# A change to a kernel

A Trainium2 kernel in raw Bass. Each change is traced through the code before it is run; then its result is given, and at the end why.

## The inputs

From the reference program:

~~~python
D_MODEL = 1024
BATCH = 1
SEQ = 256
DEPTH = 2
GRID_W = 64
NA_HEADS = 8
NA_HEAD_DIM = 64
NA_WIDTH = NA_HEADS * NA_HEAD_DIM
NA_WIN_ROWS = 8
NA_WIN_COLS = 16
NA_COL_BLOCK = NA_WIN_COLS
NA_KEY_COL_BLOCK = 2 * NA_WIN_COLS
DIFF_HEADS = 4
DIFF_HEAD_DIM = 64
DIFF_QK_WIDTH = DIFF_HEADS * 2 * DIFF_HEAD_DIM
DIFF_V_WIDTH = DIFF_HEADS * 2 * DIFF_HEAD_DIM
MLA_HEADS = 8
MLA_NOPE_DIM = 64
MLA_ROPE_DIM = 32
MLA_V_DIM = 64
MLA_Q_RANK = 384
MLA_KV_RANK = 256
MLA_WIDTH = MLA_HEADS * MLA_V_DIM
N_BRANCH = 3
BRANCH_WIDTH = 512
D_IN = 3 * NA_WIDTH + 2 * DIFF_QK_WIDTH + DIFF_V_WIDTH + MLA_Q_RANK + MLA_KV_RANK + MLA_ROPE_DIM + N_BRANCH * D_MODEL
D_FF = -(-8 * D_MODEL // (3 * 256)) * 256
ROPE_THETA = 500000.0
DIFF_ROT_DIM = DIFF_HEAD_DIM // 4
Q_BLOCK = 128
DN_ALPHA = (2 * DEPTH) ** 0.25
DN_BETA = (8 * DEPTH) ** -0.25
LN_EPS = 1e-5
RMS_EPS = 1e-6
CHUNK = 128
N_HEADS = 8
N_KV_HEADS = 2
HEAD_DIM = 64
GQA_GROUP = N_HEADS // N_KV_HEADS
SG_HEADS = 8
CONV_W = 3
def setup_inputs(seed=0):
    out = dict(first_inputs(seed))
    for name, value in second_inputs(seed + 1).items():
        if name != "x":
            out[name + "_2"] = value
    return out
def setup_inputs(seed=0):
    import zlib
    import numpy as np
    out = dict(_drawn_inputs(seed))
    spreads = {}
    factors = {'b_gate': 8.0,
     'na_rpb': 8.0,
     'diff_subln_g': 8.0,
     'mla_q_norm_g': 8.0,
     'mla_kv_norm_g': 8.0,
     'w_mla_qb': 3.157,
     'k_norm_g_2': 2.686,
     'sg_norm_g_2': 3.865,
     'conv_b_2': 3.826}
    for name, (base, spread) in spreads.items():
        noise = np.random.default_rng([zlib.crc32(name.encode()), seed]).standard_normal(out[name].shape)
        drawn = base * np.exp(spread * noise) if base else spread * noise
        out[name] = __import__('jax').numpy.asarray(drawn.astype(out[name].dtype))
    for name, factor in factors.items():
        out[name] = (out[name] * factor).astype(out[name].dtype)
    return out
~~~

## The kernel

This version passes the check below. Parts that the changes do not touch are left out, as marked.

~~~python
from contextlib import ExitStack
from collections import defaultdict, namedtuple
from itertools import chain
import math
import concourse.bass as bass
from concourse import mybir
F32 = mybir.dt.float32
F32R = mybir.dt.float32r
BF16 = mybir.dt.bfloat16
ALU = mybir.AluOpType
ACT = mybir.ActivationFunctionType
AX = mybir.AxisListType
P = 128
S = 256
D = 1024
DEPTH = 2
RING = 3
SPLIT = 4
PIECE = 2048
# ... lines 20 to 23 left out
MLA_Q, MLA_KV, MLA_R = 384, 256, 32
MLA_COL = NA_W + DIFF_W
PROJ = MLA_COL + MLA_Q + MLA_KV + MLA_R
D_IN = PROJ + 3 * D
U2, VV2, O2 = 768, 1280, 1792
ALPHA = (2 * DEPTH) ** 0.25
LN_EPS, RMS_EPS = 1e-5, 1e-6
C = NA_W
WINDOWS = (0, 8, 24, 32)
SBUF = (
    ("raw", [P, RING, PIECE], F32), ("whi", [P, SPLIT, PIECE], F32R), ("wlo", [P, SPLIT, PIECE], F32R),
    ("x", [P, 2, D], F32), ("xT", [P, 8, 2, S], F32R),
    ("aTh", [P, 4, S], F32R), ("aTl", [P, 4, S], F32R), ("bTh", [P, 5, S], F32R), ("bTl", [P, 5, S], F32R),
    ("proj", [P, 2, PROJ], F32), ("gate", [P, 2, 2 * D], F32), ("vec", [P, 2 * D], F32),
    ("rpb", [P, 8, 2, S], F32), ("qk", [P, 2, 2 * S], F32), ("prob", [P, 4, 2, S], F32),
    ("probT", [P, 2, 2 * S], F32), ("ident", [P, P], F32),
    ("rope", [P, 2, 112], F32), ("half", [P, 16], F32), ("small", [P, 64], F32),
    ("bn", [P, 2, 2, 6], F32), ("mv", [P, 2, 2], F32), ("rs", [P, 8, 2], F32), ("ri", [P, 8, 2], F32),
# ... lines 42 to 48 stand in the diff
    "x_in", "x_in2", "par", "vec", "lay", "gate_b", "gate_b2", "ln_in", "stored",
    "init",
    "dve_step", "act_step", "pool_step",
    "moments", "rstd",
    "normed",
# ... lines 54 to 65 left out
Kernel = namedtuple("Kernel", "nc t out m s raws leads free size first after call bank halves seen")
# ... lines 67 to 69 left out
    def up(self, name, n=1):
        self[name] += n
        return self[name]
def ffn_names(b, L, lag):
    seq = [((b, L, "up", c), (PIECE, PIECE)) for c in range(lag)]
    for c in range(lag, NSTEP):
        seq += [((b, L, "up", c), (PIECE, PIECE)), ((b, L, "dn", c - lag), (PIECE,))]
    return seq + [((b, L, "dn", c), (PIECE,)) for c in range(NSTEP - lag, NSTEP)]
# ... lines 78 to 83 left out
    for L in range(DEPTH):
# ... lines 85 to 98 left out
    for L in range(DEPTH):
# ... lines 100 to 110 left out
    first, after, call, size = {}, {}, {}, []
# ... lines 112 to 130 left out
def sync_program(k):
    SP, t, m, s = k.nc.sync, k.t, k.m, k.s
    n = Count()
    def load_piece(src, kts, width, src2=None):
# ... lines 135 to 145 left out
        if i >= RING:
            SP.wait_ge(s.w_lo, i - RING + 1)
        for d, a in parts:
            SP.dma_start(d, a).then_inc(k.raws[slot], 16)
        n.up("piece")
    def load_lead(src):
        i = n["piece"]
        slot = i % RING
        dst = m.raw[:, slot, :].rearrange("p (k w) -> p k w", k=4)
        if i >= RING:
            SP.wait_ge(s.w_lo, i - RING + 1)
        SP.dma_start(dst[:, 0:2], src[:, 0:2]).then_inc(k.leads[slot], 16)
        for j in (2, 3):
            SP.dma_start(dst[:, j], src[:, j]).then_inc(k.raws[slot], 16)
        n.up("piece")
    def load_ffn(b, w_in, w_out, L):
# ... lines 162 to 167 left out
        def load_down(c):
            load_piece(wo[:, 2 * c:2 * c + 2, :], 2, D)
# ... lines 170 to 178 left out
    def load_parameters(L):
        for dst, src in ((m.pcol[:], t["pcol2"][L]), (m.sgw, t["sgw"][L]),
                         (m.brow, t["brow2"][L:L + 1, :].broadcast_to([P, 640]))):
            SP.dma_start(dst, src).then_inc(s.par, 16)
    def out_of_psum(name):
# ... lines 184 to 190 stand in the diff
        w1 = t["w_in"][L].rearrange("(k p) n -> p k n", p=P)
        def load_cols(c0, width):
            for kt in (0, 4):
                load_piece(w1[:, kt:kt + 4, c0:c0 + width], 4, width)
        def load_gates(i):
            for j in range(2):
                load_cols(PROJ + i * D + j * 512, 512)
        def load_branch(i):
# ... lines 199 to 205 stand in the diff
        for j in range(2 * (L == 0), 5):
            load_cols(j * 512, 512)
            if not L and j == 2:
                SP.dma_start(m.vec[:, 0:D], t["ln_g"][0:1, :].broadcast_to([P, D])).then_inc(s.vec, 16)
                SP.dma_start(m.vec[:, D:2 * D], t["ln_b"][0:1, :].broadcast_to([P, D])).then_inc(s.vec, 16)
        load_cols(MLA_COL, MLA_Q)
        out_of_psum((1, L, "n", 2))
        for w, k0 in enumerate(WINDOWS):
            for r in range(4):
                p0 = r % 2 * 64 + k0
                SP.dma_start(m.rpb[32 * r:32 * r + 32, 2 * w:2 * w + 2, :, P:S],
                             m.proj[p0:p0 + 32, r // 2, 1024:1536].rearrange("p (a b e) -> p a b e", a=2, b=2)).then_inc(s.windows_in, 16)
        load_cols(MLA_COL + MLA_Q, MLA_KV + MLA_R)
# ... lines 219 to 227 left out
        SP.dma_start(m.vec[:, 0:D], t["b_gate"][L:L + 1, 2 * D:3 * D].broadcast_to([P, D])).then_inc(s.gate_b2, 16)
# ... lines 229 to 237 left out
        SP.dma_start(m.vec[:, 0:D], t["ln1_g"][L:L + 1, :].broadcast_to([P, D])).then_inc(s.ln_in, 16)
        SP.dma_start(m.vec[:, D:2 * D], t["ln1_b"][L:L + 1, :].broadcast_to([P, D])).then_inc(s.ln_in, 16)
        if L + 1 == DEPTH:
            SP.wait_ge(s.merged, 4 * DEPTH)
            load_parameters(0)
        load_ffn(2, t["w_ffn_in"], t["w_ffn_out"], L)
        SP.wait_ge(s.normed, 8 * L + 8)
        SP.dma_start(m.vec[:, 0:D], t["ln_g"][L + 1:L + 2, :].broadcast_to([P, D])).then_inc(s.vec, 16)
        SP.dma_start(m.vec[:, D:2 * D], t["ln_b"][L + 1:L + 2, :].broadcast_to([P, D])).then_inc(s.vec, 16)
    for L in range(DEPTH):
# ... lines 248 to 258 left out
        if L + 1 < DEPTH:
            SP.wait_ge(s.conv_up, 2 * NSTEP * L + 2)
            load_parameters(L + 1)
    for th in range(2):
        for n4 in range(2):
            o = slice(n4 * 512, n4 * 512 + 512)
            SP.wait_ge(s.normed, 8 * DEPTH + 4 * DEPTH + 2 * th + n4 + 1)
            SP.dma_start(k.out[0].rearrange("(h p) c -> p h c", p=P)[:, th, o], m.x[:, th, o]).then_inc(s.stored, 16)
    SP.wait_ge(s.stored, 64)
def pool_program(k):
    PO, t, m, s = k.nc.gpsimd, k.t, k.m, k.s
    n = Count()
    def rsqrt(sem, dst, hv, mul, eps, out=None):
        PO.wait_ge(sem, n.up(sem.name))
        PO.tensor_scalar(dst, dst, mul, eps, ALU.mult, ALU.add).then_inc(s.pool_step, 1)
        PO.wait_ge(s.pool_step, n.up("step"))
        PO.tensor_tensor(dst, dst, hv, ALU.pow).then_inc(out or s.rstd, 1)
    def rsqrt_moment(th):
        PO.wait_ge(s.moments, n.up("moments"))
        dst = m.small[:, th:th + 1]
        PO.tensor_scalar(dst, m.mv[:, th, 1:2], 1.0, LN_EPS, ALU.mult, ALU.add).then_inc(s.pool_step, 1)
        PO.wait_ge(s.pool_step, n.up("step"))
        PO.tensor_tensor(dst, dst, m.half[:, 0:1], ALU.pow).then_inc(s.rstd, 1)
    def rows(o, w):
        return m.small[:, o:o + w], m.half[:, 0:w]
    PO.wait_ge(s.init, 1)
    for th in range(2):
        rsqrt_moment(th)
    def load_bias(L):
        PO.dma_start(m.rpb[:, :, :, 0:P], t["rpb"][L]).then_inc(s.lay, 16)
    def rope_tables(L):
        PO.wait_ge(s.par, 32 + 48 * (L + 1))
        if L:
            PO.wait_ge(s.rotated, 2 * DEPTH + 2 * L)
        else:
            PO.dma_start(m.cw, t["conv"][0]).then_inc(s.conv_w, 16)
        for i in range(2):
            gain = m.brow[:, i * 64:i * 64 + 64].rearrange("p (a z d) -> p a z d", a=2, z=2)
            for j in range(2):
                for th in range(2):
                    angle = m.rope[:, th, 48 + 32 * j:80 + 32 * j].rearrange("p (a d) -> p a d", a=2)
                    c0 = D + 768 + i * 128 + j * 64
                    o = PO.tensor_tensor(m.gate[:, th, c0:c0 + 64].rearrange("p (a z d) -> p a z d", a=2, z=2),
                                         spread(angle, [P, 2, 2, 16], 2), gain, ALU.mult)
        o.then_inc(s.tables, 1)
    PO.wait_ge(s.w_hi, 4)
    load_bias(0)
    for L in range(DEPTH):
        PO.dma_start(m.pcol[:, 0:6], t["pcol1"][L]).then_inc(s.lay, 16)
# ... lines 308 to 316 stand in the diff
            PO.wait_ge(s.negm, 24 * L + 8)
            load_bias(L + 1)
        for i in range(2):
# ... lines 320 to 322 left out
            if i and L + 1 == DEPTH:
                rsqrt(s.x_sq, *rows(0, 1), 1.0 / D, RMS_EPS, out=s.x_root)
            rsqrt_moment(1)
    for L in range(DEPTH):
        if L:
            rope_tables(L)
            rsqrt(s.x_sq, *rows(0, 1), 1.0 / D, RMS_EPS, out=s.x_root)
        rsqrt(s.x_sq, *rows(1, 1), 1.0 / D, RMS_EPS, out=s.x_root)
        rsqrt(s.qk_sq, *rows(52, 4), 1.0 / 64, RMS_EPS, out=s.qk_root)
        rsqrt(s.qk_sq, *rows(32, 16), 1.0, 64 * RMS_EPS, out=s.qk_root)
        rsqrt(s.vv_sq, *rows(8, 16), 1.0 / 64, RMS_EPS, out=s.vv_root)
        rsqrt(s.out_sq, *rows(26, 2), 1.0 / 512, RMS_EPS, out=s.out_root)
        rsqrt(s.out_sq, *rows(24, 2), 1.0 / 512, RMS_EPS, out=s.out_root)
        for th in range(2):
            rsqrt(s.x_sq, *rows(28 + th, 1), 1.0 / D, RMS_EPS, out=s.x_root)
        if L + 1 < DEPTH:
            PO.wait_ge(s.conv_sum, 2 * NSTEP * (L + 1))
            PO.dma_start(m.cw, t["conv"][L + 1]).then_inc(s.conv_w, 16)
def tensor_program(k):
# ... lines 342 to 344 left out
    def gemm(name, kts, outs, width, stat, first=True, last=True, toff=0, ths=(0, 1), parts=None, before=None):
        i0 = k.first[name]
        views = []
        for i, c in enumerate(kts):
            w = c * width * len(outs(0))
            views.append([x[:, (i0 + i) % SPLIT, 0:w].rearrange("p (k n w) -> p k n w", k=c, w=width)
                          for x in (m.whi, m.wlo)])
        for th in ths:
# ... lines 353 to 377 left out
    def by_features(name, before, first, joined=True):
# ... lines 379 to 414 left out
        for kt in range(4):
# ... lines 416 to 418 left out
    def turn_x(th, n4, ready=None, centred=False):
        if centred:
            n.up("normed")
            PE.wait_ge(s.centred, n.up("centred"))
        elif ready:
            bank, nth = k.bank[ready, th]
            PE.wait_ge(k.free[bank], nth)
        else:
            PE.wait_ge(s.normed, n.up("normed"))
        x_lo[th, n4] = turn_quarter(x_cols, th, n4)
    def x_ready(th, kt):
        if kt in (0, 4):
            PE.wait_ge(s.turn_lo, x_lo[th, kt // 4])
# ... lines 432 to 439 left out
    def half(name, th, kts, width, stat, toff=0, before=None, lead=False):
        i0, b = k.first[name], next_bank(name, th)
        o, kt = ps[:, b, 0:width], 0
        for i, count in enumerate(kts):
            hi, lo = [x[:, (i0 + i) % SPLIT, 0:count * width].rearrange("p (k w) -> p k w", k=count)
                      for x in (m.whi, m.wlo)]
            if th == 0:
                PE.wait_ge(s.lead_lo if lead else s.w_lo, i0 + i + 1)
# ... lines 448 to 469 left out
        k.seen[point] = (n["pieces"], len(k.halves))
    def out_of_psum(name):
        for th in range(2):
# ... lines 473 to 495 left out
        for th in range(2):
# ... lines 497 to 538 left out
        for kt in range(2):
# ... lines 540 to 546 left out
        for kt in range(2):
# ... lines 548 to 567 left out
        k.bank[name, th] = (b, used[b])
        return b
    PE.wait_ge(s.par, 32)
# ... lines 571 to 596 stand in the diff
        g0, h0 = n.up("groups", 4) - 4, n.up("heads", 8) - 8
        p0, m0 = n.up("probs", 8) - 8, n.up("pairs", 4) - 4
        steps = chain(cols("n", 2), cols("d", 0), cols("d", 1), chunk((1, L, "lq"), (4, 4), MLA_Q, xT),
                      chunk((1, L, "lkv"), (4, 4), MLA_KV + MLA_R, xT), cols("d", 2))
        fill = filler((1, L, "na"), steps, 2200)
# ... lines 602 to 624 left out
        g0, h0 = n.up("groups", 4) - 4, n.up("heads", 8) - 8
        m_na, p0, y0 = m0, n.up("probs", 4) - 4, 4 * L
        PE.wait_ge(s.rotated, 2 * L + 1)
        turn_pair(g0, 0, C, C + 512)
        for i, width in enumerate(cols("g", 0, 0)):
# ... lines 630 to 679 left out
        g0, h0 = n.up("groups", 8) - 8, n.up("heads", 8) - 8
        p0, m0 = n.up("probs", 8) - 8, n.up("pairs", 4) - 4
        def turn_latent(h):
            PE.wait_ge(s.qk_out, g0 + h)
            for j, c in enumerate((96 * h, 768 + 96 * h)):
                for th in range(2):
                    mm = PE.transpose(ps[0:96, 6, j * S + th * P:j * S + (th + 1) * P], m.proj[:, th, c:c + 96], m.ident[:])
            mm.then_inc(s.qk_turned, 1)
# ... lines 688 to 696 stand in the diff
                PE.wait_ge(s.exped, h0)
                turn_blocks(lambda kt, th: m.proj[:, th, C + 1024 + kt * P:C + 1024 + (kt + 1) * P], 4, 3)
        n.up("turn_lo", 4)
# ... lines 700 to 704 left out
        fill = filler((1, L, "ml"), chain(*steps), 1500)
# ... lines 706 to 764 left out
        for i, (j, th, before) in enumerate(((0, 0, merged_ready), (1, 0, None), (0, 1, merged_ready), (1, 1, w_turn))):
# ... lines 766 to 776 left out
        def up(c, ths=(0, 1), parts=None, before=None):
            gemm((1, L, "up", c), (4, 4), wide((0, 1), 2 * FC), 2 * FC, xT, ths=ths, parts=parts, before=before)
        def down(c, ths=(0, 1), before=None):
            gemm((1, L, "dn", c), (2,), narrow, 512, hidden_blocks(m, c), first=c == 0, last=c == NSTEP - 1, ths=ths,
                 before=before)
# ... lines 782 to 793 left out
        up(0, before=up_turn)
# ... lines 795 to 820 left out
    for L in range(DEPTH):
        def x_ready_turn(th, kt):
# ... lines 823 to 825 left out
        for i, (name, kts, width, th, before) in enumerate((("q", (4, 4), 512, 0, x_ready), ("k", (8,), 256, 0, x_ready_turn),
                                                            ("q", (4, 4), 512, 1, x_ready), ("k", (8,), 256, 1, None))):
# ... lines 828 to 831 left out
        g0, h0 = n.up("groups", 4) - 4, n.up("heads", 8) - 8
        p0, m0 = n.up("probs", 8) - 8, n.up("pairs", 4) - 4
# ... lines 834 to 843 left out
        for th in range(2):
# ... lines 845 to 888 left out
        for g in range(5):
# ... lines 890 to 894 left out
            if g < 4:
                PE.wait_ge(s.qk_out, g0 + g + 1)
                PE.wait_ge(s.exped, h0 + 2 * g)
                for th in range(2):
                    for j in range(2):
                        rows = slice(64 * j, 64 * j + 64)
# ... lines 901 to 935 left out
        for i, (j, th, before) in enumerate(((0, 0, outputs_ready), (1, 0, None), (0, 1, out_turn), (1, 1, None))):
# ... lines 937 to 954 left out
        def up(c, before=None):
            gemm((2, L, "up", c), (4, 4), wide((0, 1), 2 * FC), 2 * FC, xT, before=before)
# ... lines 957 to 967 left out
        def down(c, th, before=None):
            if not th:
                PE.wait_ge(s.h_lo, n.up("h_lo"))
            gemm((2, L, "dn", c), (2,), narrow, 512, aT, first=c == 0, last=c == NSTEP - 1, toff=c % 2 * 2, ths=(th,),
                 before=before)
# ... lines 973 to 992 left out
        up(0, before=up_turn)
# ... lines 994 to 998 left out
        for th in range(2):
# ... lines 1000 to 1004 left out
def scalar_program(k):
# ... lines 1006 to 1008 left out
    def split_to(pieces):
        while n["split"] < min(pieces, len(k.size)):
            i = n.up("split") - 1
            slot, w = i % RING, k.size[i]
            AC.wait_ge(k.raws[slot], 32 * (i // RING + 1))
            if i >= SPLIT:
                AC.wait_ge(s.w_used, i - SPLIT + 1)
            AC.activation(m.whi[:, i % SPLIT, 0:w], m.raw[:, slot, 0:w], ACT.Copy).then_inc(s.w_hi, 1)
    def split(times=1):
        split_to(n["split"] + times)
    def turn_hi_quarter(th, n4, scale=1.0):
        AC.wait_ge(s.turned, n.up("turned"))
        AC.activation(m.xTh[:, 4 * n4:4 * n4 + 4, th * P:(th + 1) * P],
                      ps[:, 4 + 2 * th + n4, :].rearrange("p (k s) -> p k s", k=4), ACT.Copy,
                      scale=scale).then_inc(s.turn_hi, 1)
    def turn_hi(th):
        for n4 in range(2):
            turn_hi_quarter(th, n4)
    def split_lead(h):
        i = n["split"]
        slot, o = i % RING, slice(h * PIECE // 2, (h + 1) * PIECE // 2)
        AC.wait_ge((k.raws if h else k.leads)[slot], (32 if h else 16) * (i // RING + 1))
        AC.activation(m.whi[:, i, o], m.raw[:, slot, o], ACT.Copy).then_inc(s.w_hi if h else s.lead_hi, 1)
        n.up("split", h)
    def turn_hi_scaled(th, n4):
        y = m.prob[:, 2 * th + n4].rearrange("p t (k s) -> p (t k) s", k=2)
        AC.wait_ge(s.turned, n.up("turned"))
        for kt in range(4):
            c = 4 * n4 + kt
            a = AC.activation(y[:, kt, :], ps[:, 4 + 2 * th + n4, kt * P:(kt + 1) * P], ACT.Identity,
                              bias=m.norm0[:, 8 + c:9 + c], scale=m.norm0[:, c:c + 1])
        a.then_inc(s.scaled, 1)
        AC.wait_ge(s.scaled, n.up("scaled"))
        AC.activation(m.xTh[:, 4 * n4:4 * n4 + 4, th * P:(th + 1) * P], y, ACT.Copy).then_inc(s.turn_hi, 1)
    def turn_hi_gains(th, n4, col):
        AC.wait_ge(s.turned, n.up("turned"))
        for kt in range(4):
            a = AC.activation(m.xTh[:, 4 * n4 + kt, th * P:(th + 1) * P], ps[:, 4 + 2 * th + n4, kt * P:(kt + 1) * P], ACT.Copy,
                              scale=m.pcol[:, col + 4 * n4 + kt:col + 4 * n4 + kt + 1])
# ... lines 1048 to 1053 left out
    def evict(name, th):
        L, kind = name[1:3]
# ... lines 1056 to 1058 left out
        if kind in ("q", "k") and name[0] == 2:
# ... lines 1060 to 1067 left out
            AC.activation(dst, src, ACT.Square, scale=root).then_inc(free, 1)
            return
        if kind == "vv":
            v = m.proj[:, th, VV2:VV2 + 512]
            wait_sum(name, th)
            AC.activation(v, o, ACT.Gelu_apprx_tanh, scale=root).then_inc(free, 1)
            AC.wait_ge(free, nth)
            AC.activation(m.gate[:, th, 640:1152], v, ACT.Square).then_inc(s.vv_squared, 1)
        if kind == "u" and th:
            for half in range(2):
                bank, nth = k.bank[name, half]
                wait_sum(name, half)
                AC.activation(m.proj[:, half, U2:U2 + 512], ps[:, bank, :], ACT.Gelu_apprx_tanh,
                              scale=m.small[:, half:half + 1]).then_inc(k.free[bank], 1)
        if kind == "t":
            AC.wait_ge(s.turned, n.up("turned"))
            for i in range(2):
                kt = 2 * name[3] + i
                AC.activation(m.bTh[:, kt, :], o[:, i * S:(i + 1) * S], ACT.Copy,
                              scale=m.pcol[:, 4 + kt:5 + kt]).then_inc(s.turn_hi, 1)
        if kind in ("n", "d"):
            c0 = name[3] * 512 + (C if kind == "d" else 0)
            wait_sum(name, th)
            scale = 0.125 if name[2:] == ("n", 0) else 1.0
            AC.activation(m.proj[:, th, c0:c0 + 512], o, ACT.Copy, scale=scale).then_inc(free, 1)
        if kind in ("lq", "lkv"):
            c0, width, rank, col = (MLA_COL, MLA_Q, MLA_Q, 24) if kind == "lq" else (MLA_COL + MLA_Q, MLA_KV + MLA_R, MLA_KV, 26)
            wait_sum(name, th)
            q = AC.activation(m.gate[:, th, 512:512 + rank], o[:, 0:rank], ACT.Square, accum_out=m.small[:, col + th:col + th + 1])
            if th:
                q.then_inc(s.moments, 1)
            AC.activation(m.proj[:, th, c0:c0 + width], o[:, 0:width], ACT.Copy).then_inc(free, 1)
        if kind == "g":
            g = m.gate[:, th, (name[3] > 0) * D + name[4] * 512:(name[3] > 0) * D + name[4] * 512 + 512]
            AC.wait_ge(free, nth)
            AC.activation(g, g, ACT.Tanh, scale=0.5).then_inc(s.gate_tanh, 1)
# ... lines 1104 to 1111 left out
    def catch(*point, ahead=SPLIT):
        pieces, halves = k.seen[point]
        ended = k.halves[n["halves"]:halves]
        n["halves"] = halves
        for name, th in ended:
            if name[2] != "g":
                evict(name, th)
        split_to(pieces + ahead)
# ... lines 1120 to 1127 stand in the diff
            for th in range(2):
                dst = m.prob[:, h % 4, th, 0:P if biased else S]
                src = dst if biased else ps[:, 3 + h % 2, th * S:(th + 1) * S]
                e = AC.activation(dst, src, ACT.Exp, bias=m.negm[:, h % 4, 1, th:th + 1], scale=scale,
                                  accum_out=m.rs[:, h, th:th + 1])
            e.then_inc(s.exped, 1)
    def probs_out(p0, i, m_free, width=2 * S):
# ... lines 1135 to 1144 left out
    def outputs_hi(kts, bank):
        AC.wait_ge(s.o_turned, n.up("o_turned"))
        for i, kt in enumerate(kts):
            a = AC.activation(m.aTh[:, kt, :], ps[:, bank, i * S:(i + 1) * S], ACT.Copy, scale=m.pcol[:, kt:kt + 1])
        a.then_inc(s.o_hi, 1)
    def blocks_hi(dst, nkt, bank0, koff=0, gain=None):
        for b in range((nkt + 1) // 2):
# ... lines 1152 to 1157 left out
            else:
                for kt in kts:
                    AC.activation(dst[:, koff + kt, :], bank[:, kt % 2, :], ACT.Copy, scale=gain(kt)).then_inc(s.turn_hi, 1)
    def out_squares(col, c0):
        for th in range(2):
# ... lines 1163 to 1165 left out
    def x_squares(th, col):
        AC.activation(m.gate[:, th, 0:D], m.x[:, th, :], ACT.Square, accum_out=m.small[:, col + th:col + th + 1]).then_inc(s.x_sq, 1)
    AC.dma_start(m.norm0[:], t["norm0"]).then_inc(s.norm0_in, 16)
    AC.wait_ge(s.init, 1)
# ... lines 1170 to 1187 stand in the diff
        for i in (1, 2):
            catch(1, L, "n", i)
        catch(1, L, "n", 3, ahead=SPLIT - 2)
        h0, p0, m0 = n.up("heads", 8) - 8, n.up("probs", 8) - 8, n.up("pairs", 4) - 4
        catch(1, L, "na", 0, 0, ahead=SPLIT - 1)
        for g in range(5):
            if g < 4:
                exp_pair(h0, p0 + 2 * g - 2, g, 1.0, biased=True)
            catch(1, L, "na", g, 1, ahead=0 if g else SPLIT)
            if g == 0:
                AC.wait_ge(s.lam, L + 1)
# ... lines 1199 to 1207 stand in the diff
        catch(1, L, "na", 5, 0)
        catch(1, L, "df", "pre", 4)
        blocks_hi(m.bTh, 3, 3, gain=lambda kt: m.pcol[:, kt:kt + 1])
        blocks_hi(m.bTh, 2, 5, koff=3, gain=lambda kt: m.pcol[:, 3 + kt:4 + kt])
        for i in (9, 15):
            catch(1, L, "df", "pre", i)
        h0, p0 = n.up("heads", 8) - 8, n.up("probs", 4) - 4
        catch(1, L, "df", 0, 0)
        for g in range(5):
            if g < 4:
                exp_pair(h0, p0 + g - 1, g, 0.125)
# ... lines 1219 to 1222 left out
            split_to(k.seen[1, L, "df", g, 2][0] + SPLIT)
            catch(1, L, "df", g, 3)
            if g:
                AC.wait_ge(s.heads_mixed, n.up("diff"))
                for th in range(2):
                    o, ri = ps[:, 7, ((g - 1) % 2 * 2 + th) * P:((g - 1) % 2 * 2 + th + 1) * P], m.ri[:, 2 * g - 2, th:th + 1]
                    q = AC.activation(m.gate[:, th, D + 896:2 * D], o, ACT.Square, scale=ri,
                                      accum_out=m.small[:, 15 + 4 * th + g:16 + 4 * th + g])
                    y = AC.activation(m.proj[:, th, C + 1024 + P * (g - 1):C + 1024 + P * g], o, ACT.Copy, scale=ri)
                if g == 4:
# ... lines 1233 to 1250 stand in the diff
            catch(1, L, "ml", g, 3)
            if g:
                pair_hi(m0, g - 1)
        catch(1, L, "ml", 5, 0)
# ... lines 1255 to 1332 left out
    for L in range(DEPTH):
        if L:
            AC.wait_ge(s.normed, 8 * DEPTH + 4 * L + 2)
        else:
            AC.wait_ge(s.normed, 8 * DEPTH + 2)
        x_squares(0, 0)
        catch(2, L, "q", 0, ahead=SPLIT - 1)
        for n4 in range(2):
# ... lines 1341 to 1346 left out
        for i, ahead in ((4, SPLIT), (9, 0), (15, 0)):
            catch(2, L, "pre", i, ahead=ahead)
        h0, p0, m0 = n.up("heads", 8) - 8, n.up("probs", 8) - 8, n.up("pairs", 4) - 4
# ... lines 1350 to 1392 left out
        for n4 in range(2):
# ... lines 1394 to 1396 left out
        for n4 in range(2):
            turn_hi_gains(1, n4, 24)
        for th in range(2):
# ... lines 1400 to 1409 left out
        def centre(c, src, pair):
            for f in (2 * pair, 2 * pair + 1):
                w = m.cw[:, c, f, :]
                e = AC.activation(conv[:, f, :], src[:, f, :], ACT.Identity, bias=w[:, 3:4], scale=w[:, 1:2])
            e.then_inc(s.conv_in, 1)
# ... lines 1415 to 1431 left out
        up = (2, L, "up", 0)
        for th in range(2):
            wait_sum(up, th)
            AC.activation(up4[:, th, :], ps[:, th, :], ACT.Copy, scale=m.small[:, 28 + th:29 + th]).then_inc(s.conv_up, 1)
# ... lines 1436 to 1442 left out
        for c in range(1, NSTEP):
# ... lines 1444 to 1450 left out
            centre(c, feats, 0)
# ... lines 1452 to 1456 left out
            centre(c, feats, 1)
# ... lines 1458 to 1468 left out
def vector_program(k):
    DV, m, s = k.nc.vector, k.m, k.s
    ps = m.ps
    n = Count()
    def then(i):
        i.then_inc(s.dve_step, 1)
        DV.wait_ge(s.dve_step, n.up("step"))
    def split_to(pieces):
        while n["split"] < min(pieces, len(k.size)):
            i = n.up("split") - 1
            slot, w = i % RING, k.size[i]
            DV.wait_ge(s.w_hi, i + 1)
            DV.tensor_tensor(m.wlo[:, i % SPLIT, 0:w], m.raw[:, slot, 0:w], m.whi[:, i % SPLIT, 0:w].bitcast(F32),
                             ALU.subtract).then_inc(s.w_lo, 1)
    def split(times=1):
        split_to(n["split"] + times)
    def stats(th, n4):
        b = DV.bn_stats(m.bn[:, th, n4, :], m.x[:, th, n4 * 512:n4 * 512 + 512])
# ... lines 1487 to 1492 stand in the diff
        DV.wait_ge(s.w_hi if h else s.lead_hi, i + 1)
# ... lines 1494 to 1502 stand in the diff
        h = m.xTh[:, 4 * n4:4 * n4 + 4, th * P:(th + 1) * P]
        DV.wait_ge(s.turn_hi, n.up("turn_hi"))
# ... lines 1505 to 1519 stand in the diff
        for n4 in n4s:
            c = slice(n4 * 512, n4 * 512 + 512)
            then(DV.scalar_tensor_tensor(out=m.x[:, th, c], in0=m.x[:, th, c], scalar=m.mv[:, th, 0:1], in1=m.vec[:, c],
                                         op0=ALU.subtract, op1=ALU.mult))
            DV.scalar_tensor_tensor(out=m.x[:, th, c], in0=m.x[:, th, c], scalar=m.small[:, th:th + 1],
                                    in1=m.vec[:, D + n4 * 512:D + n4 * 512 + 512], op0=ALU.mult,
                                    op1=ALU.add).then_inc(s.normed, 1)
    def turn_lo_quarter(th, n4, scale=1.0):
        h = m.xTh[:, 4 * n4:4 * n4 + 4, th * P:(th + 1) * P]
        DV.wait_ge(s.turn_hi, n.up("turn_hi"))
        DV.scalar_tensor_tensor(out=m.xTl[:, 4 * n4:4 * n4 + 4, th * P:(th + 1) * P],
                                in0=ps[:, 4 + 2 * th + n4, :].rearrange("p (k s) -> p k s", k=4), scalar=scale,
                                in1=h.bitcast(F32), op0=ALU.mult, op1=ALU.subtract).then_inc(s.turn_lo, 1)
    def turn_lo(th):
        for n4 in range(2):
            turn_lo_quarter(th, n4)
    def turn_lo_gains(th, n4, col):
        DV.wait_ge(s.turn_hi, n.up("turn_hi"))
        for kt in range(4 * n4, 4 * n4 + 4):
            o = slice(th * P, (th + 1) * P)
# ... lines 1540 to 1549 left out
        for th in range(2):
            bank, nth = k.bank[name, th]
            DV.wait_ge(k.free[bank], nth)
    def evict(name, th):
        L, kind = name[1:3]
# ... lines 1555 to 1572 left out
        if kind in ("s", "a"):
# ... lines 1574 to 1579 left out
            DV.scalar_tensor_tensor(out=x, in0=o, scalar=m.small[:, col:col + 1], in1=x, op0=ALU.mult, op1=ALU.add).then_inc(free, 1)
# ... lines 1581 to 1584 left out
        if kind == "g":
# ... lines 1586 to 1592 left out
            DV.tensor_tensor(m.gate[:, th, c0:c0 + 512], o, m.vec[:, v0:v0 + 512], ALU.add).then_inc(free, 1)
# ... lines 1594 to 1598 left out
        if kind == "b":
# ... lines 1600 to 1603 left out
            DV.scalar_tensor_tensor(out=g, in0=g, scalar=1.0, in1=o, op0=ALU.add, op1=ALU.mult).then_inc(free, 1)
            if i:
                both = m.gate[:, th, j * 512:j * 512 + 512]
                DV.wait_ge(free, nth)
                add = DV.tensor_tensor(both, both, g, ALU.add)
                if i == 2:
                    add.then_inc(s.merged, 1)
        if kind == "w":
            x = m.x[:, th, name[3] * 512:name[3] * 512 + 512]
            wait_sum(name, th)
            DV.scalar_tensor_tensor(out=x, in0=x, scalar=ALPHA, in1=o, op0=ALU.mult, op1=ALU.add).then_inc(free, 1)
            DV.wait_ge(free, nth)
            stats(th, name[3])
    def catch(*point, ahead=SPLIT):
        pieces, halves = k.seen[point]
        for name, th in k.halves[n["halves"]:halves]:
            evict(name, th)
        n["halves"] = halves
        split_to(pieces + ahead)
    def rotate_diff(L):
        rows = m.proj[:, :, C:C + 1024].rearrange("p t (h d) -> p t h d", d=64)
# ... lines 1625 to 1629 left out
    def scale_latents(L):
        for name, col, wd, o in (("lq", MLA_COL, MLA_Q, 24), ("lkv", MLA_COL + MLA_Q, MLA_KV, 26)):
            out_of_psum((1, L, name))
            DV.wait_ge(s.rstd, n.up("rstd"))
# ... lines 1634 to 1653 left out
    def qk_out(rows, buf):
        DV.wait_ge(s.qk_turned, n.up("groups"))
        DV.tensor_copy(m.qk[0:rows, buf, :], ps[0:rows, 6, :]).then_inc(s.qk_out, 1)
# ... lines 1657 to 1660 left out
    def maxima(h0, g, scale):
        for h in (2 * g, 2 * g + 1):
            DV.wait_ge(s.scored, h0 + h + 1)
            then(DV.tensor_reduce(m.negm[:, h % 4, 0, :], ps[:, 3 + h % 2, :].rearrange("p (t s) -> p t s", t=2), AX.X, ALU.max))
            DV.tensor_scalar(m.negm[:, h % 4, 1, :], m.negm[:, h % 4, 0, :], -scale, None, ALU.mult).then_inc(s.negm, 1)
# ... lines 1666 to 1675 left out
    def normalise_pair(h0, g, width=S):
# ... lines 1677 to 1686 left out
        then(DV.scalar_tensor_tensor(out=m.ri[:, 2 * g + 1, :], in0=m.ri[:, 2 * g + 1, :], scalar=m.small[:, 8:9],
                                     in1=m.rs[:, 2 * g, :], op0=ALU.mult, op1=ALU.mult))
        p1, p2 = m.prob[:, 2 * g % 4], m.prob[:, (2 * g + 1) % 4]
        for th in range(2):
# ... lines 1691 to 1701 left out
    def blocks_lo(lo, hi, nkt, bank0, koff=0, gain=None):
        for b in range((nkt + 1) // 2):
            kts = range(2 * b, min(2 * b + 2, nkt))
            bank = ps[:, bank0 + b, :].rearrange("p (k s) -> p k s", k=2)
            if gain is None:
                sl = slice(koff + 2 * b, koff + 2 * b + len(kts))
# ... lines 1708 to 1716 left out
    def rotate(x1, x2, c, sn, tmp1, tmp2):
        DV.tensor_tensor(tmp1, x1, sn, ALU.mult)
        then(DV.tensor_tensor(tmp2, x2, sn, ALU.mult))
        DV.tensor_tensor(x1, x1, c, ALU.mult)
        then(DV.tensor_tensor(x2, x2, c, ALU.mult))
        DV.tensor_tensor(x1, x1, tmp2, ALU.subtract)
        return DV.tensor_tensor(x2, x2, tmp1, ALU.add)
    def outputs_lo(kts, bank):
        DV.wait_ge(s.o_hi, n.up("o_hi"))
        for i, kt in enumerate(kts):
# ... lines 1727 to 1730 left out
    DV.wait_ge(s.x_in, 16)
    for n4 in range(2):
        stats(0, n4)
    for L in range(DEPTH):
# ... lines 1735 to 1755 stand in the diff
        for i in (0, 1):
            catch(1, L, "n", i)
        lv = m.gate[:, 0, 0:256].rearrange("p (a b d) -> p a b d", a=2, b=2)
        lp = m.gate[:, 1, 0:128].rearrange("p (a d) -> p a d", a=2)
        DV.wait_ge(s.lay, 64 * (L + 1))
        then(DV.tensor_tensor(lp, lv[:, :, 0, :], lv[:, :, 1, :], ALU.mult))
        DV.tensor_reduce(m.small[:, 4:6], lp, AX.X, ALU.add).then_inc(s.lam, 1)
        catch(1, L, "n", 2)
        catch(1, L, "n", 3, ahead=SPLIT - 2)
# ... lines 1765 to 1772 stand in the diff
            if g < 4:
                biased_maxima(h0, p0, g)
            if g < 3:
                qk_by_columns((g + 1) % 2)
            catch(1, L, "na", g, 1, ahead=0 if g else SPLIT)
            if g == 3:
                normalise_pair(h0, g, P)
            if g == 1:
                DV.wait_ge(s.lam_exp, L + 1)
                then(DV.scalar_tensor_tensor(out=m.small[:, 8:9], in0=m.small[:, 6:7], scalar=-1.0, in1=m.small[:, 7:8],
                                             op0=ALU.mult, op1=ALU.add))
                DV.tensor_tensor(m.small[:, 8:9], m.small[:, 8:9], m.lamc[:, 0:1], ALU.subtract)
                then(DV.tensor_tensor(m.pcol[:, 6:7], m.pcol[:, 5:6], m.lamc[:, 1:2], ALU.mult))
            catch(1, L, "na", g, 2)
# ... lines 1787 to 1792 stand in the diff
        qk_out(P, 0)
        catch(1, L, "df", "pre", 4)
        blocks_lo(m.bTl, m.bTh, 3, 3, gain=lambda kt: m.pcol[:, kt:kt + 1])
        blocks_lo(m.bTl, m.bTh, 2, 5, koff=3, gain=lambda kt: m.pcol[:, 3 + kt:4 + kt])
        for i in (9, 15):
            catch(1, L, "df", "pre", i)
        catch(1, L, "df", 0, 0)
        for g in range(5):
# ... lines 1801 to 1811 left out
            split_to(k.seen[1, L, "df", g, 2][0] + SPLIT)
            catch(1, L, "df", g, 3, ahead=SPLIT - 1)
        catch(1, L, "df", 5, 0, ahead=SPLIT - 2)
# ... lines 1815 to 1821 stand in the diff
        ss = m.small[:, 16:24].rearrange("p (t h) -> p t h", t=2)
        DV.wait_ge(s.heads_out, 4 * L + 4)
        DV.wait_ge(s.rstd, n.up("rstd"))
        DV.tensor_tensor(y, y, ss.unsqueeze(3).broadcast_to([P, 2, 4, P]), ALU.mult).then_inc(s.subln, 1)
        blocks_lo(m.bTl, m.bTh, 4, 3, gain=lambda kt: m.pcol[:, 6:7])
        catch(1, L, "ml", "pre", 15)
        catch(1, L, "ml", 0, 0)
        for g in range(5):
# ... lines 1830 to 1835 left out
            catch(1, L, "ml", g, 1, ahead=0 if g else SPLIT)
            catch(1, L, "ml", g, 2)
            if g < 3:
                qk_out(96, 1)
            catch(1, L, "ml", g, 3, ahead=SPLIT - 1)
            if g:
                pair_lo(g - 1)
        catch(1, L, "ml", 5, 0, ahead=SPLIT - 2)
# ... lines 1844 to 1865 left out
        def add_down(th, name):
# ... lines 1867 to 1870 left out
            DV.scalar_tensor_tensor(out=m.x[:, th], in0=m.x[:, th], scalar=ALPHA, in1=m.down[:, th], op0=ALU.mult,
                                    op1=ALU.add).then_inc(s.x_sum, 1)
# ... lines 1873 to 1893 left out
        def features_out(c, pair):
# ... lines 1895 to 1898 left out
            DV.tensor_tensor(m.prob[:, pair], ps[:, 2 - 2 * pair:4 - 2 * pair, 0:S], m.prob[:, 2 + pair], ALU.add).then_inc(s.up_read, 1)
# ... lines 1900 to 1924 left out
        for n4 in range(2):
            stats(0, n4)
        DV.wait_ge(s.vec, 32 * (L + 2))
# ... lines 1928 to 1939 left out
        for n4 in range(2):
# ... lines 1941 to 1943 left out
    for L in range(DEPTH):
        split_to(k.after[2, L, "k"])
        catch(2, L, "q", 0, ahead=SPLIT - 1)
        for n4 in range(2):
# ... lines 1948 to 1959 left out
        DV.tensor_reduce(root_k, sq[:, :, 8:10, :], AX.X, ALU.add).then_inc(s.qk_sq, 1)
        DV.tensor_reduce(root_q, sq[:, :, 0:8, :].rearrange("p t h d -> p t h d"), AX.X, ALU.add).then_inc(s.qk_sq, 1)
# ... lines 1962 to 1972 left out
        for th in range(2):
            rotate_rows(th, 512, 2, 1)
        for th in range(2):
# ... lines 1976 to 1982 left out
        h0, m0 = n.up("heads", 8) - 8, 8 * DEPTH + 4 * L
# ... lines 1984 to 2004 left out
        DV.tensor_reduce(root_v, sv, AX.X, ALU.add).then_inc(s.vv_sq, 1)
# ... lines 2006 to 2044 left out
        for n4 in range(2):
# ... lines 2046 to 2048 left out
        for n4 in range(2):
# ... lines 2050 to 2065 left out
        def features_out(c, pair):
# ... lines 2067 to 2073 left out
            DV.tensor_tensor(feats[:, fs, :], ps[:, 2 - 2 * pair:4 - 2 * pair, 0:S], lows[:, fs, :], ALU.add).then_inc(s.conv_read, 1)
# ... lines 2075 to 2103 left out
        for th in range(2):
            for n4 in range(2):
# ... lines 2106 to 2112 left out
                DV.tensor_tensor(m.x[:, th, o], m.x[:, th, o], m.down[:, th, o], ALU.add).then_inc(s.normed, 1)
# ... lines 2114 to 2182 left out
~~~

## The check

Each version is built for the chip and then run in the instruction-level simulator with its race detector on. The run must end, and the outputs must be finite and agree with the reference within bounds. A version can fail by a data race, a semaphore race, a deadlock, NaN or inf, wrong values, a read of memory that it has not written, or a refusal by the build. The simulator fills memory that was never written with NaN and refuses most reads of bytes that still belong to an earlier tile. The race detector takes semaphore waits and drains, with what follows from them, as order. Queue order serves between TensorE's matmuls and transposes, except in the row-tile case below; on another engine it does not order a compute instruction's write after an earlier compute instruction's read, whatever the distance. It also counts as data races, when nothing orders them, two engines on one PSUM bank and 32-partition quadrant, reads included; two matmuls from different row tiles of one tiling mode into one bank and quadrant; and two Pool instructions in which different Q7 cores both read or both write the same 16 partitions, the cores being counted from each operand's start partition. A wait on an engine's compute instruction covers its earlier compute instructions. Most reads of SBUF or PSUM bytes last written under another tensor's name are refused, padding included.

## Change 1, to the kernel above

~~~diff
--- before.py
+++ after.py
@@ -42,7 +42,7 @@
     ("negm", [P, 4, 2, 2], F32), ("pcol", [P, 32], F32), ("lamc", [P, 2], F32), ("norm0", [P, 16], F32),
 )
 SEMS = (
-    "raw0", "raw1", "raw2", "lead0", "lead1", "lead2", "lead_hi", "lead_lo", "norm0_in", "centred", "scaled",
+    "raw0", "raw1", "raw2", "lead0", "lead1", "lead2", "lead_hi", "lead_lo", "norm0_in", "centred", "scaled", "x_gain",
     "w_hi", "w_lo", "w_used",
     "th0_sum",
     "free0", "free1", "free2",
@@ -184,7 +184,8 @@
         for th in range(2):
             bank, nth = k.bank[name, th]
             SP.wait_ge(k.free[bank], nth)
-    SP.dma_start(m.x[:, 0, :], t["x"][0, 0:P, :]).then_inc(s.x_in, 16)
+    for th, sem in enumerate((s.x_in, s.x_in2)):
+        SP.dma_start(m.x[:, th, :], t["x"][0, th * P:(th + 1) * P, :]).then_inc(sem, 16)
     for dst, src in ((m.ident[:], t["ident"]), (m.rope[:], t["rope"].rearrange("(h p) c -> p h c", p=P))):
         SP.dma_start(dst, src).then_inc(s.par, 16)
     for L in range(DEPTH):
@@ -199,7 +200,6 @@
             for j in range(2):
                 load_block(t["w_branch"][L, i], (0, 4), j * 512, 512)
         if not L:
-            SP.dma_start(m.x[:, 1, :], t["x"][0, P:S, :]).then_inc(s.x_in2, 16)
             for j in range(2):
                 for kt in (0, 4):
                     load_lead(w1[:, kt:kt + 4, j * 512:j * 512 + 512])
@@ -308,9 +308,9 @@
         PO.dma_start(m.lamc[:], t["lamc"][L:L + 1, :].broadcast_to([P, 2])).then_inc(s.lay, 16)
         PO.dma_start(m.gate[:, 0, 0:256], t["lam"][L:L + 1, :].broadcast_to([P, 256])).then_inc(s.lay, 16)
         PO.wait_ge(s.lay, 64 * (L + 1))
+        rsqrt(s.moments, *rows(24, 2), 1.0 / MLA_Q, RMS_EPS)
         PO.wait_ge(s.normed, 8 * L + 4)
         PO.dma_start(m.vec[:], t["b_gate"][L:L + 1, 0:2 * D].broadcast_to([P, 2 * D])).then_inc(s.gate_b, 16)
-        rsqrt(s.moments, *rows(24, 2), 1.0 / MLA_Q, RMS_EPS)
         rsqrt(s.moments, *rows(26, 2), 1.0 / MLA_KV, RMS_EPS)
         rsqrt(s.moments, *rows(16, 8), 1.0 / P, RMS_EPS)
         if L + 1 < DEPTH:
@@ -571,26 +571,24 @@
     def identity_products(count):
         for _ in range(count):
             PE.transpose(ps[:, 0, 0:P], m.ident[:], m.ident[:])
-    identity_products(9)
+    identity_products(5)
     for L in range(DEPTH):
         def cols(*name):
             return chunk((1, L, *name), (4, 4), 512, xT)
         def branch(i, j, stat, before=None):
             return chunk((1, L, "b", i, j), (4,), 512, stat, before=before)
         if not L:
-            for n4, count in ((0, 4), (1, 14)):
-                turn_x(0, n4, centred=True)
+            for th, n4, count in ((0, 0, 2), (0, 1, 0), (1, 0, 14)):
+                turn_x(th, n4, centred=True)
                 identity_products(count)
         def x_ready_turn(th, kt):
             x_ready(th, kt)
             if L and kt == 7:
                 for n4 in range(2):
                     turn_x(1, n4)
-        def x_ready_centred(th, kt):
-            x_ready(th, kt)
-            if not L and kt in (5, 6):
-                turn_x(1, kt - 5, centred=True)
-        for i, (j, th, before) in enumerate(((0, 0, x_ready_centred), (1, 0, x_ready_turn), (0, 1, x_ready), (1, 1, None))):
+            if not L and kt == 3:
+                turn_x(1, 1, centred=True)
+        for i, (j, th, before) in enumerate(((0, 0, x_ready), (1, 0, x_ready_turn), (0, 1, x_ready), (1, 1, None))):
             for width in half((1, L, "n", j), th, (4, 4), 512, xT, before=before, lead=not L):
                 pass
             mark((1, L, "n", i))
@@ -688,9 +686,9 @@
         PE.wait_ge(s.rotated, 2 * L + 2)
         turn_latent(0)
         for i, width in enumerate(cols("g", 1, 0)):
-            if i in (4, 9, 15):
+            if i in (6, 9, 15):
                 mark((1, L, "ml", "pre", i))
-            if i == 4:
+            if i == 6:
                 turn_latent(1)
             if i == 11:
                 PE.wait_ge(s.subln, L + 1)
@@ -1120,8 +1118,8 @@
         for name, th in ended:
             if name[2] == "g":
                 evict(name, th)
-    def exp_pair(h0, p_free, g, scale, biased=False):
-        for h in (2 * g, 2 * g + 1):
+    def exp_pair(h0, p_free, g, scale, biased=False, heads=(0, 1)):
+        for h in [2 * g + j for j in heads]:
             AC.wait_ge(s.negm, h0 + h + 1)
             if p_free > 0:
                 AC.wait_ge(s.probs_turned, p_free)
@@ -1170,18 +1168,15 @@
     AC.activation(m.small[:, 60:61], m.half[:, 0:1], ACT.Exp)
     for L in range(DEPTH):
         if not L:
-            split_lead(0)
+            n.up("split")
             AC.wait_ge(s.norm0_in, 16)
             turn_hi_scaled(0, 0)
-            split_lead(1)
+            split_lead(0)
             turn_hi_scaled(0, 1)
-            for h in (0, 1, 0):
+            for h in (1, 0, 1, 0, 1):
                 split_lead(h)
-            turn_hi_scaled(1, 0)
-            split_lead(1)
-            turn_hi_scaled(1, 1)
-            for h in (0, 1):
-                split_lead(h)
+            for n4 in range(2):
+                turn_hi_scaled(1, n4)
         catch(1, L, "n", 0)
         if L:
             turn_hi(1)
@@ -1199,9 +1194,11 @@
                 AC.activation(m.small[:, 6:8], m.small[:, 4:6], ACT.Exp).then_inc(s.lam_exp, 1)
             if g:
                 probs_out(p0, 2 * g - 2, m0 + g - 1, S)
-            catch(1, L, "na", g, 2, ahead=SPLIT - (g > 2))
+            catch(1, L, "na", g, 2, ahead=SPLIT - (g > 2) if g != 1 else 0)
             if g:
                 probs_out(p0, 2 * g - 1, m0 + g - 1, S)
+            if g == 1:
+                split_to(k.seen[1, L, "na", g, 2][0] + SPLIT)
             catch(1, L, "na", g, 3)
             if g:
                 windows_hi(m0, g - 1)
@@ -1233,18 +1230,22 @@
                     q.then_inc(s.moments, 1)
                 y.then_inc(s.heads_out, 1)
         catch(1, L, "df", 5, 0)
-        for i in (4, 9):
+        for i in (6, 9):
             catch(1, L, "ml", "pre", i)
         blocks_hi(m.bTh, 4, 3, gain=lambda kt: m.pcol[:, 6:7])
         catch(1, L, "ml", "pre", 15)
         h0, p0, m0 = n.up("heads", 8) - 8, n.up("probs", 8) - 8, n.up("pairs", 4) - 4
         catch(1, L, "ml", 0, 0)
         for g in range(5):
-            if g < 4:
+            if g < 3:
                 exp_pair(h0, p0 + 2 * g - 2, g, 96 ** -0.5)
+            if g == 3:
+                exp_pair(h0, p0 + 2 * g - 2, g, 96 ** -0.5, heads=(0,))
             catch(1, L, "ml", g, 1, ahead=0 if g else SPLIT)
             if g:
                 probs_out(p0, 2 * g - 2, m0 + g - 1)
+            if g == 3:
+                exp_pair(h0, p0 + 2 * g - 2, g, 96 ** -0.5, heads=(1,))
             catch(1, L, "ml", g, 2)
             if g:
                 probs_out(p0, 2 * g - 1, m0 + g - 1)
@@ -1487,6 +1488,10 @@
         if n4:
             then(b)
             DV.bn_aggr(m.mv[:, th, :], m.bn[:, th, :, :].rearrange("p a b -> p (a b)")).then_inc(s.moments, 1)
+    def round_lead(h):
+        o = slice(h * PIECE // 2, (h + 1) * PIECE // 2)
+        DV.wait_ge((k.raws if h else k.leads)[0], 32 if h else 16)
+        DV.tensor_copy(m.whi[:, 0, o], m.raw[:, 0, o]).then_inc(s.w_hi if h else s.lead_hi, 1)
     def split_lead(h):
         i = n["split"]
         slot, o = i % RING, slice(h * PIECE // 2, (h + 1) * PIECE // 2)
@@ -1494,9 +1499,10 @@
         DV.tensor_tensor(m.wlo[:, i, o], m.raw[:, slot, o], m.whi[:, i, o].bitcast(F32),
                          ALU.subtract).then_inc(s.w_lo if h else s.lead_lo, 1)
         n.up("split", h)
-    def centre(th):
-        DV.wait_ge(s.rstd, n.up("rstd"))
-        for n4 in range(2):
+    def centre(th, n4s=(0, 1)):
+        if 0 in n4s:
+            DV.wait_ge(s.rstd, n.up("rstd"))
+        for n4 in n4s:
             x = m.x[:, th, n4 * 512:n4 * 512 + 512]
             DV.tensor_scalar(x, x, m.mv[:, th, 0:1], m.small[:, th:th + 1], ALU.subtract, ALU.mult).then_inc(s.centred, 1)
     def turn_lo_scaled(th, n4):
@@ -1505,15 +1511,12 @@
         DV.tensor_tensor(m.xTl[:, 4 * n4:4 * n4 + 4, th * P:(th + 1) * P],
                          m.prob[:, 2 * th + n4].rearrange("p t (k s) -> p (t k) s", k=2), h.bitcast(F32),
                          ALU.subtract).then_inc(s.turn_lo, 1)
-    def scale_x():
+    def scale_x(th, i):
         DV.wait_ge(s.vec, 32)
-        for i, op in enumerate((ALU.mult, ALU.add)):
-            for th in range(2):
-                a = DV.tensor_tensor(m.x[:, th], m.x[:, th], m.vec[:, i * D:(i + 1) * D], op)
-                if i:
-                    a.then_inc(s.normed, 2)
-            if not i:
-                then(a)
+        if i:
+            DV.wait_ge(s.x_gain, th + 1)
+        DV.tensor_tensor(m.x[:, th], m.x[:, th], m.vec[:, i * D:(i + 1) * D], (ALU.mult, ALU.add)[i]).then_inc(
+            (s.x_gain, s.normed)[i], (1, 2)[i])
     def apply(th, n4s=(0, 1)):
         if 0 in n4s:
             DV.wait_ge(s.rstd, n.up("rstd"))
@@ -1735,21 +1738,24 @@
         n0 = k.first[1, L, "n", 0]
         if not L:
             DV.wait_ge(s.x_in2, 16)
-            stats(1, 0)
+            for n4 in range(2):
+                stats(1, n4)
             centre(0)
-            stats(1, 1)
+            centre(1, (0,))
+            round_lead(0)
             split_lead(0)
+            round_lead(1)
             turn_lo_scaled(0, 0)
-            split_lead(1)
+            for h in (1, 0):
+                split_lead(h)
             turn_lo_scaled(0, 1)
-            centre(1)
-            for h in (0, 1, 0):
+            for h in (1, 0, 1):
                 split_lead(h)
-            turn_lo_scaled(1, 0)
-            split_lead(1)
-            turn_lo_scaled(1, 1)
+            centre(1, (1,))
             for h in (0, 1):
                 split_lead(h)
+            for n4 in range(2):
+                turn_lo_scaled(1, n4)
         split_to(n0 + 4)
         if L:
             turn_lo(1)
@@ -1765,8 +1771,6 @@
         h0, p0 = n.up("heads", 8) - 8, n.up("probs", 8) - 8
         qk_by_columns(0)
         catch(1, L, "na", 0, 0, ahead=SPLIT - 1)
-        if not L:
-            scale_x()
         for g in range(5):
             if g in (1, 2, 3):
                 normalise_pair(h0, g - 1, P)
@@ -1787,6 +1791,8 @@
             catch(1, L, "na", g, 3, ahead=SPLIT - 1)
             if g:
                 windows_lo(g - 1)
+            if not L and g < 4:
+                scale_x(g % 2, g // 2)
         catch(1, L, "na", 5, 0)
         h0 = n.up("heads", 8) - 8
         n.up("probs", 4)
@@ -1815,7 +1821,7 @@
         h0 = n.up("heads", 8) - 8
         n.up("probs", 8)
         qk_out(96, 0)
-        catch(1, L, "ml", "pre", 4)
+        catch(1, L, "ml", "pre", 6)
         qk_out(96, 1)
         catch(1, L, "ml", "pre", 9)
         y = m.proj[:, :, C + 1024:C + 1536].rearrange("p t (h d) -> p t h d", d=P)
~~~

### Trace

1. Hunks in order.
 - SEMS: adds `x_gain`.
 - Sync: both halves of `m.x` load at the start, on `x_in` and `x_in2`; the later `x_in2` load goes.
 - Pool: the `rows(24, 2)` rsqrt moves above the wait for `normed` 8L+4.
 - Tensor: 5 identity products, not 9. Turns (0,0), (0,1), (1,0) come first and (1,1) at kt 3 of the second half. The `ml` pre mark 4 becomes 6.
 - Scalar: `exp_pair` takes `heads`. Piece 0 is no longer split here, and the lead and turn order changes. A split is delayed at `na` g 1, the pre mark changes, and `ml` g 3 exponentials are divided.
 - Vector: new `round_lead` writes `whi[:, 0]` and increments `lead_hi` and `w_hi`. `centre` takes quarters, `scale_x` is cut in four, lead order changes, and the pre mark is 6.

2. Input loads. `for th, sem in enumerate((s.x_in, s.x_in2))` gives each half its own semaphore at 16. Vector waits `x_in` 16 before `stats(0, n4)` and `x_in2` 16 before `stats(1, n4)`. Each has a single increment of 16, so this closes.

3. Do the centred counts still match? Vector `centre(0)` makes `centred` 1 and 2, `centre(1, (0,))` makes 3 and `centre(1, (1,))` makes 4. PE takes 1, 2, 3 in the three early turns and 4 at kt 3 of half (1,0). The `rstd` count rises only where 0 is in `n4s`, so it is 1 then 2, as Pool's two `rsqrt_moment` calls supply. The fourth `centred` comes after Vector has split pieces 1 and 2. Those need Scalar leads standing before `turn_hi_scaled(1, 0)`, hence not behind turn (1,1). No cycle appears here.

4. Scalar order in layer 0. `n.up("split")` sets the count to 1 without touching piece 0. Then come `turn_hi_scaled(0, 0)`, `split_lead(0)` for i=1, `turn_hi_scaled(0, 1)`, and h = 1, 0, 1, 0, 1 for i = 1, 2, 2, 3, 3, then both turns of th 1. The `whi` slots 1, 2, 3 are fresh. Each h=0 increments `lead_hi`, each h=1 increments `w_hi`.

5. Vector order: `round_lead(0)`, `split_lead(0)` with i=0, `round_lead(1)`, `turn_lo_scaled(0, 0)`, then `split_lead(1)` with i=0. The copy ends in `.then_inc(s.w_hi if h else s.lead_hi, 1)`. The next instruction's wait is `DV.wait_ge(s.w_hi if h else s.lead_hi, i + 1)`, which is `lead_hi` >= 1. The totals are right: 4 increments each over pieces 0 to 3. The new fact is that value 1 is meant from Vector, values 2 to 4 from Scalar.

6. Can Scalar's first `lead_hi` increment come before Vector's? List what Scalar needs for `split_lead(0)`, i=1: `init` 1, from Vector's `memset` ahead of everything else there; `norm0_in` 16; `turned` 1 for `turn_hi_scaled(0, 0)`; its own `scaled`; `leads[1]` 16. `turned` 1 follows PE's turn of (0,0), which waits for `centred` 1. On Vector `centred` 1 comes from the first instruction of `centre(0)`, ahead of `round_lead(0)`. `leads[1]` comes from Sync's second lead load, which waits for nothing from Vector since `i >= RING` is false at i=1. `raws` and `w_used` do not enter that function. Nothing in this chain follows the completion of `round_lead(0)`.

7. Is the reverse excluded by something on Vector? `round_lead(0)` waits `leads[0]` 16 and stands behind all of `centre(0)` and `centre(1, (0,))`, while turn (0,0) needs only `centred` 1. So with piece 1's lead and turn (0,0) done first, Scalar can raise `lead_hi` to 1 before Vector's copy completes. Vector's wait for 1 is then met by the wrong increment. The DRAIN does not rescue the read of `whi[:, 0]`: the Trainium skill states that without a semaphore a same-engine read after a write on VectorE may see stale data. Even where Vector is first in time, two unordered increments can meet the value 1.

8. Does `w_hi` show the same? Vector's `split_lead(1)` at i=0 waits `w_hi` >= 1. Scalar's first `w_hi` increment (i=1, h=1) follows `turned` 2, from PE's turn (0,1) on `centred` 2, again ahead of `round_lead(1)`. Vector waits `turn_hi` 1 between, which orders Scalar's turn (0,0) before Vector, not Vector's copy before Scalar's increment. So both semaphores have the fault. Pool's wait `w_hi` >= 4 needs an increment sum and is less exposed. In the old kernel all these increments came from Scalar, one in-order source.

9. `scale_x(g % 2, g // 2)` for g = 0 to 3 gives (0,0), (1,0), (0,1), (1,1). `x_gain` is 1 after g 0 and 2 after g 1; the adds wait for 1 and 2. `normed` rises by 2 at g 2 and g 3, reaching 4. The PE reads of `m.x` are ordered before the first multiply by the four `turn_hi` waits in `turn_lo_scaled`. Pool overwrites `m.vec` only after `normed` 4, behind both adds. This closes.

10. Moving Pool's lq rsqrt keeps the `moments` and `rstd` order: lq, lkv, heads. It reads `small[:, 24:26]` after lq's `moments` increment on Scalar. The printed `na` loop on Vector has no direct `rstd` wait, so waiting for `normed` before lkv makes no visible cycle.

11. Divided exponentials: `heads=(0,)` runs before `probs_out` and `heads=(1,)` after, both with the same `p_free`; head order stays 6 then 7. The pre mark is 6 in all three programs. At `na` g 1 the extra split runs after the second `probs_out`; whether PE needs a later piece before that turn rests on lines left out.

12. Weighing: the surest fault is the two-engine use of `lead_hi` at value 1, with `w_hi` just behind. It is present in the printed order whatever the timing, and it is met within the first instructions. A stale `whi` read would follow only on some schedules. The forecast is a semaphore race reported on `lead_hi` or `w_hi`.

Verdict before the run: it fails with a semaphore race (chance of passing: 17 in 100).

### Result

The version failed with a semaphore race.

~~~text
SemaphoreRace: Activation (I-9392) increments semaphore 106:lead_hi from 1 to 2 and is not ordered after DVE (I-11607)'s wait for it >= 1, which can be met by DVE (I-11605) (incremented it to 1) and also by this update: on hardware the wait may pass after either.
~~~

## Trying a fix

Steps 6 and 7 found it: DVE I-11605 is `round_lead(0)`, I-11607 carries the wait for `lead_hi` 1, and Activation I-9392 is the unordered piece 1 increment. Step 8's `w_hi` twin needs the same cure: Scalar's first increments must follow Vector's, with the totals kept.

~~~diff
--- before.py
+++ after.py
@@ -1027,4 +1027,6 @@
         slot, o = i % RING, slice(h * PIECE // 2, (h + 1) * PIECE // 2)
         AC.wait_ge((k.raws if h else k.leads)[slot], (32 if h else 16) * (i // RING + 1))
+        if i == 1:
+            AC.wait_ge(s.w_hi if h else s.lead_hi, 1)
         AC.activation(m.whi[:, i, o], m.raw[:, slot, o], ACT.Copy).then_inc(s.w_hi if h else s.lead_hi, 1)
         n.up("split", h)
~~~

Only Vector can now raise either semaphore to 1, and every Scalar increment follows it, so both waits at piece 0 count the right write. All later counts stay as they were. Neither rounding waits for Scalar: both stand before `turn_lo_scaled(0, 0)` and need only their loads, so the two new waits close no cycle. The risk is a second fault hidden behind this one, in the divided exponentials or the moved marks, where PE lines are left out. Chance of passing: 84 in 100.

The patched version passed the check.

The pass confirms that the two waits give the order which the check asks for on `lead_hi` and brought no deadlock. The `w_hi` wait was not tested alone, and the patched version was not run on a chip. The patch cures the fault and keeps the change; it gives up Scalar rounding piece 1 ahead of Vector's copies of piece 0. A semaphore of its own for `round_lead`, with the later counts lowered by one, should keep that overlap.

## Why change 1 failed

The rule is for a wait for at least a count: an increment that it did not count, but by which it can also be met in place of one that it counted, must be ordered after the wait, or after the increments that it counted. The patch supplies the second order. Before the change Scalar made every printed increment of `lead_hi` and `w_hi`, from one queue.

A chip could be harmed (not run): if Scalar's increment comes first, the subtraction may read `whi` behind an unfinished copy, and the Trainium skill's VectorE page says the DRAIN does not make a same-engine read after a write safe.

The trace in hindsight. One detail of step 6 is false: `raws` does stand in Scalar's `split_lead`, as `k.raws if h else k.leads`, though the h = 0 call does not use it, so the conclusion holds. Steps 5 to 7 decided it, and the message shows the case on which step 7 closes, with Vector's increment first. Step 8's fault on `w_hi` is not named by the message; the patched version orders it as well, so no run shows it alone. Its "less exposed" for Pool's wait was left unproved. Step 11 left open whether the delayed split at `na` g 1 starves PE, as the lines are left out. The patched version keeps that split, so the check met no deadlock there.

To carry over. When part of a producer's work moves to a second engine, check each counting semaphore it carried: if both engines now increment it, look for an order that puts the other engine's next increment after the new engine's wait, or after the increment which that wait counts.
